# A change to a kernel

A Trainium2 kernel in Tile. Each change is traced through the code before it is run; then its result is given, and at the end why.

## The inputs

From the reference program:

~~~python
D_MODEL = 1024
BATCH = 1
SEQ = 256
DEPTH = 2
HEAD_DIM = 64
N_HEAD_SLOTS = D_MODEL // HEAD_DIM
MIX_WIDTH = N_HEAD_SLOTS * HEAD_DIM
HEADS_PER_MIXER = N_HEAD_SLOTS // 2
KV_HEADS = 2
GROUP = HEADS_PER_MIXER // KV_HEADS
HQ = HEADS_PER_MIXER * HEAD_DIM
KVW = KV_HEADS * HEAD_DIM
Q_BLOCK = 128
NSA_CMP_LEN = 32
NSA_CMP_STRIDE = 16
NSA_SEL_LEN = 64
NSA_SEL_TOP = 8
NSA_WINDOW = 512
NSA_FORCE = 1e4
SWA_WINDOW = 128
MOBA_BLOCK = 256
MOBA_TOP = 3
MOBA_Q_CHUNK = 32
REL_BUCKETS = 32
REL_MAX_DIST = 128
D_FF = ((8 * D_MODEL // 3 + 255) // 256) * 256
RMS_EPS = 1e-6
NEG = -1e30
AB_WIDTH = HQ + 6 * KVW + 3 * HEADS_PER_MIXER + HQ + 2 * KVW
CD_WIDTH = HQ + 2 * KVW + 3 * HQ
N_EVEN = (DEPTH + 1) // 2
N_ODD = DEPTH // 2
ATTN_HEADS = 8
ATTN_WIDTH = ATTN_HEADS * HEAD_DIM
GLA_HEADS = 4
GLA_DK = 64
GLA_DV = 128
GLA_K_WIDTH = GLA_HEADS * GLA_DK
GLA_V_WIDTH = GLA_HEADS * GLA_DV
GLA_GATE_RANK = 16
GLA_TAU = 16.0
GLA_CHUNK = 64
ROPE_THETA = 500000.0
def setup_inputs(seed=0):
    out = dict(first_inputs(seed))
    for name, value in second_inputs(seed + 1).items():
        if name != "x":
            out[name + "_2"] = value
    return out
def setup_inputs(seed=0):
    import zlib
    import numpy as np
    out = dict(_drawn_inputs(seed))
    spreads = {}
    factors = {'swa_sinks': 3.789}
    for name, (base, spread) in spreads.items():
        noise = np.random.default_rng([zlib.crc32(name.encode()), seed]).standard_normal(out[name].shape)
        drawn = base * np.exp(spread * noise) if base else spread * noise
        out[name] = __import__('jax').numpy.asarray(drawn.astype(out[name].dtype))
    for name, factor in factors.items():
        out[name] = (out[name] * factor).astype(out[name].dtype)
    return out
~~~

## The kernel

This version passes the check below. Parts that the changes do not touch are left out, as marked.

~~~python
import math
from contextlib import ExitStack
import numpy as np
import concourse.bass as bass
from concourse import mybir
import concourse._compat as _compat
def _warn_once_fixed(msg, *args, **kwargs):
    pass
_compat.warn_once_per_call_stack = _warn_once_fixed
_compat.log.warn_once_per_call_stack = _warn_once_fixed
F32 = mybir.dt.float32
F32R = mybir.dt.float32r
# ... lines 13 to 19 left out
P = 128
D = 1024
# ... lines 22 to 26 left out
INV8 = 0.125
# ... lines 28 to 53 left out
def _add(name, a):
    a = np.asarray(a, np.float32)
    full = np.zeros((P, a.shape[1]), np.float32)
# ... lines 57 to 115 left out
def _gateup(wg, wu):
    a = wg.reshape(2, 4, P, NU, 256)
# ... lines 118 to 120 left out
def _narrow(w):
# ... lines 122 to 127 stand in the diff
        pool = lambda name, bufs, **k: ctx.enter_context(tc.tile_pool(name=name, bufs=bufs, **k))
        self.cst = pool("cst", 1)
        self.raw = pool("raw", 2)
        self.whi = pool("whi", 4)
        self.wlo = pool("wlo", 4)
        self.h4 = pool("h4", 2)
        self.bs = pool("bs", 3)
        self.sm = pool("sm", 2)
        self.psY = [pool(f"psY{t}", 2, space=PSUM) for t in range(2)]
        self.psG = pool("psG", 2, space=PSUM)
        self.psT = pool("psT", 2, space=PSUM)
        self.dram = pool("dram", 1, space=DRAM)
        self.units = {}
        self.silu = None
    def pool(self, name):
        return self.tc.tile_pool(name=name, bufs=1, reuse_waits="tile")
    def w(self, name, shape, dt=F32, bufs=1):
        return self.ph.tile(list(shape), dt, name=name, tag=name, bufs=bufs)
# ... lines 146 to 148 left out
        return self.bs.tile(list(shape), F32, name=name, tag="junk")
    def small(self, name, shape, bufs=2):
        return self.sm.tile(list(shape), F32, name=name, tag=name, bufs=bufs)
    def tps(self, shape, name="pt"):
        return self.psT.tile(list(shape), F32, name=name, tag="pt")
# ... lines 154 to 165 left out
    def unit(self, src, shape, phase=False):
        nc = self.nc
        n = int(np.prod(shape))
        if phase:
            raw, hi, lo = self.w("draw", [P, 2048], F32, 2), *self.pair("d", [P, 2048], 2)
        else:
            raw = self.raw.tile([P, 2048], F32, name="raw", tag="raw")
            hi = self.whi.tile([P, 2048], F32R, name="whi", tag="whi")
            lo = self.wlo.tile([P, 2048], F32R, name="wlo", tag="wlo")
        nc.sync.dma_start(raw[:, :n], src)
        nc.scalar.activation(hi[:, :n], raw[:, :n], AF.Copy)
        nc.vector.tensor_sub(lo[:, :n], raw[:, :n], hi[:, :n].bitcast(F32))
        r = lambda x: x[:, :n].rearrange("p (k c) -> p k c", k=shape[0])
        return r(hi), r(lo)
# ... lines 180 to 185 left out
        return [(hi, lo)]
# ... lines 187 to 193 stand in the diff
        return self.units[key]
    def mm3(self, out, hT, k, wu, kk, start, stop, cs=None):
        hi, lo = hT[:2]
        wh, wl = wu
        wh, wl = (wh[:, kk], wl[:, kk]) if cs is None else (wh[:, kk, cs], wl[:, kk, cs])
        mm = self.nc.tensor.matmul
        mm(out, hi[:, k], wh, start=start, stop=False)
        mm(out, hi[:, k], wl, start=False, stop=False)
        mm(out, lo[:, k], wh, start=False, stop=stop)
    def proj(self, hT, W, ncol=512):
# ... lines 204 to 211 stand in the diff
        self.nc.scalar.activation(out, ps, AF.Copy, scale=scale)
    def rstd(self, v, n, tag):
# ... lines 214 to 217 left out
        nc.vector.tensor_scalar(y, a, -1.0, float(0x5F1FFFF9), op0=OP.mult, op1=OP.add)
        y = tl[:, 1]
        e = 1 + 3.1e-7
        for it, (c1, c0) in enumerate(((-0.703952253, 0.703952253 * 2.38924456), (-0.5 * e, 1.5 * e))):
# ... lines 222 to 231 left out
    def split(self, ps, hi, lo, scale=1.0):
        nc = self.nc
        nc.scalar.activation(hi, ps, AF.Copy, scale=scale)
        if isinstance(scale, float) and scale == 1.0:
            nc.vector.tensor_sub(lo, ps, hi.bitcast(F32))
        else:
            nc.vector.scalar_tensor_tensor(lo, ps, scale, hi.bitcast(F32), op0=OP.mult, op1=OP.subtract)
    def split_bd(self, ps, hi, lo, scale):
        sc = self.cap(scale)
        for half in range(2):
# ... lines 242 to 244 left out
    def meansq(self, src, tag):
# ... lines 246 to 250 left out
        v = self.small(f"v{tag}", [P, 1])
        nc.vector.scalar_tensor_tensor(v, acc[:, 0:1], EPS, acc[:, 1:2], op0=OP.add, op1=OP.add)
        return v
    def transposes(self, blocks, name="pt"):
        pt = self.tps([P, len(blocks), P], name)
        for k, b in enumerate(blocks):
            self.nc.tensor.transpose(pt[:, k], b, self.ident)
        return pt
    def pre_norm(self, t, m):
        nc = self.nc
        x = self.x[t]
        halves = [x[:, :512], x[:, 512:]]
# ... lines 263 to 268 stand in the diff
                src = self.junk("xn")
# ... lines 270 to 272 left out
            if m < 4:
                ht = self.junk("ht", [P, 4, P])
                s = self.scol[m][:, g * 4:g * 4 + 4]
                for k in range(4):
                    nc.scalar.activation(hi[:, g * 4 + k], pt[:, k], AF.Identity, scale=a[:, k:k + 1],
                                         bias=s[:, k:k + 1])
                    nc.vector.tensor_scalar(ht[:, k], pt[:, k], a[:, k:k + 1], s[:, k:k + 1],
                                            op0=OP.mult, op1=OP.add)
                nc.vector.tensor_sub(lo[:, g * 4:g * 4 + 4], ht, hi[:, g * 4:g * 4 + 4].bitcast(F32))
            else:
                for k in range(4):
                    self.split(pt[:, k], hi[:, g * 4 + k], lo[:, g * 4 + k], a[:, k:k + 1])
        if m >= 4:
# ... lines 286 to 291 stand in the diff
        x = self.x[t]
        yg = []
        for c in range(2):
            u = self.junk("yg")
            nc.vector.tensor_mul(u, y[c], self.gw[m][:, c * 512:c * 512 + 512])
            yg.append(u)
        r = self.rstd(v, 1, f"y{t}")
        for c in range(2):
            cs = slice(c * 512, c * 512 + 512)
            nc.vector.scalar_tensor_tensor(x[:, cs], yg[c], r, x[:, cs], op0=OP.mult, op1=OP.add)
            if m == self.upto - 1:
                nc.sync.dma_start(self.out[t * P:(t + 1) * P, cs], x[:, cs])
    def mod_chunk(self, m, ch, pool=None):
# ... lines 305 to 319 left out
        pt = self.tps([P, 512], "pm")
        if ch < 4:
# ... lines 322 to 326 left out
            else:
                t = self.small("msc", [P, 4])
                nc.vector.scalar_tensor_tensor(t, pt[:, :4], 1.0, self.col(f"bsc{m}")[:, o:o + 4],
                                               op0=OP.add, op1=OP.add)
                nc.vector.tensor_mul(self.acol[m][:, o:o + 4], t, self.col(f"nw{m}")[:, o:o + 4])
        else:
            o = (ch - 4) * 512
            if ch == 4:
# ... lines 335 to 340 left out
            nc.vector.tensor_mul(gw, gw, b)
# ... lines 342 to 347 stand in the diff
        nc.scalar.dma_start(tab, self.i["rel"])
# ... lines 349 to 351 left out
        pt = self.tps([P, 512], "pe")
# ... lines 353 to 357 left out
        self.big = [p.tile([P, 8, 256], F32, name=f"big{b}") for b, p in enumerate(self.bigp)]
        for b in range(2):
# ... lines 360 to 362 left out
            for k in range(4):
# ... lines 364 to 370 stand in the diff
        for n, (a, b) in enumerate(((q[0], k[0]), (q[0], k[1]), (q[1], k[0]))):
            nc.tensor.matmul(s, a, b[:, :, :nk], start=(n == 0), stop=(n == 2))
        pr = self.w(f"pr{t}", [P, 2, nk], F32, 2)
        st = self.small(f"st{t}", [P, 3, 2], 4)
        for half in range(2):
            nc.vector.tensor_tensor_reduce(pr[:, half], s[:, half], bias_of(half), -1.0,
                                           1e30 if sink is None else sink[half],
# ... lines 378 to 414 stand in the diff
            if r is None:
                nc.vector.tensor_mul(g, sg, pg[:, 256:])
            else:
                nc.vector.scalar_tensor_tensor(g, pg[:, 256:], r, sg, op0=OP.mult, op1=OP.mult)
            pt = self.transposes([g[:, k * P:(k + 1) * P] for k in range(2)], "pgt")
            gT = self.pair("g", [P, 2, P], 2)
            self.split(pt, *gT)
# ... lines 422 to 428 stand in the diff
            for t in range(2):
                for u, wu, wd in W:
                    tile(u, t, wu, wd)
# ... lines 432 to 442 stand in the diff
        nsink = self.w("nsink", [P, 8])
        nc.vector.tensor_scalar_mul(nsink, sink, -1.0)
        wg = self.small_unit(self.i["abg"], 24)
# ... lines 446 to 452 stand in the diff
        heads = lambda z, j: z.rearrange("p (a j) d -> p a j d", a=2)[:, :, j]
        stats = lambda z, j: z.rearrange("p (a j) -> p a j", a=2)[:, :, j]
        big = self.big
        def keys(n, pt, t):
# ... lines 457 to 479 stand in the diff
                    pt = ptk[:, 2 * i:2 * i + 2]
                    nc.vector.tensor_copy(k2[i][0:64, :, t * P:(t + 1) * P], pt[0:64])
                    if t == 0:
                        nc.vector.tensor_copy(k2[i][64:128, :, 0:P - 1], pt[64:128, :, 1:])
# ... lines 484 to 510 stand in the diff
                if b == 0:
                    nc.vector.tensor_mul(heads(oa[t], j), o, f)
                else:
                    for half in range(2):
# ... lines 515 to 561 stand in the diff
            kp = self.junk("kp", [P, 16, 2, 15])
            for g in range(2):
                for w in (0, 8):
                    src = k2[i][:, g, 2 * w:2 * w + 240].rearrange("p (n i) -> p i n", i=16)
# ... lines 566 to 570 left out
                                 stop=(l == 15))
# ... lines 572 to 577 stand in the diff
        half = self.cap("half")
        for g in range(2):
            self.split(pt[:, g * 15:g * 15 + 15], kc[0][:, g, :15], kc[1][:, g, :15], half[:, g:g + 1])
        for z in kc:
# ... lines 582 to 588 stand in the diff
    def nsa_cmp(self, t, q, gate, oa):
        nc = self.nc
        nb = 15 if t else 7
        kc, vbd = self.cmp
        s = self.yps(t, [P, 2, 4, 16], "psc")
        for j in range(4):
            for n, (a, b) in enumerate(((0, 0), (0, 1), (1, 0))):
# ... lines 596 to 598 left out
        nc.vector.tensor_add(z, s.rearrange("p a j n -> p (a j) n")[:, :, :nb],
                             self.big[0][:, :, (31 if t else 159)::16])
        mx = self.small("mxc", [P, 8])
        nc.vector.tensor_reduce(mx, z, axis=AX.X, op=OP.max)
        nc.vector.tensor_sub(z, z, mx.unsqueeze(2).broadcast_to([P, 8, nb]))
        pc = self.pcmp
        nc.scalar.activation(pc[:, :, :nb], z, AF.Exp)
        f = self.small("fc", [P, 8])
        nc.vector.tensor_reduce(f, pc[:, :, :nb], axis=AX.X, op=OP.add)
        nc.vector.reciprocal(f, f)
# ... lines 609 to 623 stand in the diff
        vd = [self.w(f"vd{t}", [P, 4, P]) for t in range(2)]
        oa = [self.w(f"oa{t}", [P, 8, 64]) for t in range(2)]
        ob = [self.w(f"ob{t}", [P, 8, 64]) for t in range(2)]
        flat = lambda z: z.rearrange("p h d -> p (h d)")
# ... lines 628 to 673 stand in the diff
        z = self.yps(t, [P, n, 2, P], "pz")
        for kt in range(n):
            for m, (a, b) in enumerate(((0, 0), (0, 1), (1, 0))):
                nc.tensor.matmul(z[:, kt], kd[kt][a], q[b], start=(kt + m == 0), stop=(m == 2), skip_group_check=True)
        sp = self.w(f"sp{t}", [P, n, 2, P])
        nc.scalar.activation(sp, z, AF.Abs)
        nc.scalar.activation(sp, sp, AF.Exp, scale=-1.0)
        nc.scalar.activation(sp, sp, AF.Ln, bias=1.0)
        nc.vector.scalar_tensor_tensor(sp, z, 0.0, sp, op0=OP.max, op1=OP.add)
        strict = lambda x: nc.gpsimd.affine_select(out=x, in_=x, pattern=[[0, 2], [1, P]], compare_op=OP.is_gt,
                                                   fill=0.0, base=0, channel_multiplier=-1)
# ... lines 685 to 690 stand in the diff
            for x in (hi, lo):
                nc.tensor.matmul(z[:, 0], self.nr[:, 1], x[:, 1], start=False, stop=(x is lo), skip_group_check=True)
# ... lines 693 to 705 stand in the diff
        gb = self.col(f"glab{l}")
# ... lines 707 to 710 left out
        gain = {}
        for n, tag in (("an", "macc"), ("gn", "gb")):
            gain[n] = self.bs.tile([P, 512], F32, name=n, tag=tag, bufs=1)
            nc.scalar.dma_start(gain[n], self.row_bcast(f"{n}{l}"))
        wl = self.small_unit(self.i["hylow"][l], 16)
        av = [self.w(f"av{t}", [P, 4, P]) for t in range(2)]
        gv = [self.w(f"gv{t}", [P, 4, P]) for t in range(2)]
        sg = [self.w(f"sgr{t}", [P, 512]) for t in range(2)]
        oa = [self.w(f"oa{t}", [P, 8, 64]) for t in range(2)]
        ob = [self.w(f"ob{t}", [P, 4, P]) for t in range(2)]
# ... lines 721 to 742 stand in the diff
            q[t, j] = self.pair(f"q{t}", [P, P], 2)
            ts = slice(t * P, t * P + P)
# ... lines 745 to 778 stand in the diff
        rp = self.cap("rope")[:, t * 32:t * 32 + 32]
        b = lambda c, n: c.unsqueeze(1).broadcast_to([P, 4, n])
        m = [self.small(f"rp{i}", [P, 4, 16]) for i in range(2)]
# ... lines 782 to 785 left out
    def gla_prep(self, t, st, hT, wl, wgu, gb):
# ... lines 787 to 789 left out
        pt = self.transposes([st[:, j * P:(j + 1) * P] for j in range(4)])
        for half in range(2):
            nc.scalar.activation(q[:, :, half], pt[:, :2], AF.Copy, scale=self.cap("half8")[:, half:half + 1])
        nc.vector.tensor_copy(k, pt[:, 2:])
        pr = self.junk("gpr", [P, 4, 64])
        nc.vector.scalar_tensor_tensor(pr.rearrange("p h d -> p (h d)"), st[:, :256], INV8, st[:, 256:],
# ... lines 796 to 802 stand in the diff
        nc.tensor.transpose(pt, gl, self.ident)
# ... lines 804 to 813 left out
        nc.scalar.activation(a, a, AF.Exp, scale=-1.0)
# ... lines 815 to 830 left out
    def gla_levels(self, t, gla):
        nc = self.nc
        g = gla[t]
# ... lines 834 to 837 left out
        for lv in range(1, 8):
            w, hf = 1 << lv, 1 << (lv - 1)
            n = P // w
            blk = lambda z: z.rearrange("p c (n w) -> p c n w", w=w)
# ... lines 842 to 854 stand in the diff
            pp = self.tps([P, 4, 64], "pgp")
            for p in range(2):
                nc.tensor.matmul(pp[:, 2 * p:2 * p + 2], X[:, p], Y[:, p], start=True, stop=True)
            if lv == 7:
                nc.vector.tensor_copy(at[0:64, :, 64:], pp[0:64])
# ... lines 860 to 865 stand in the diff
                nc.tensor.matmul(pp[:, 2 * p:2 * p + 2], gla[0]["x"][:, p], g["x"][:, p], start=True, stop=True)
            g["ax"] = self.w("gax", [P, 4, P])
            nc.scalar.activation(g["ax"], pp, AF.Copy)
    def gla_out(self, t, gla, gv, sg, ob):
        nc = self.nc
        o = self.yps(t, [P, 4, P], "pgo")
        for h in range(4):
            if t:
                nc.tensor.matmul(o[:, h], gla[1]["ax"][:, h], gv[0][:, h], start=(h == 0), stop=False,
                                 skip_group_check=True)
            nc.tensor.matmul(o[:, h], gla[t]["at"][:, h], gv[t][:, h], start=(t == 0 and h == 0), stop=True,
                             skip_group_check=True)
        ss = self.small("ss4", [P, 4])
        for h in range(4):
            junk = self.junk("sqj")
            nc.scalar.activation(junk[:, :P], o[:, h], AF.Square, accum_out=ss[:, h:h + 1])
        nc.vector.tensor_scalar(ss, ss, 1.0 / 128.0, EPS, op0=OP.mult, op1=OP.add)
        r = self.rstd(ss, 4, f"g{t}")
        nc.vector.tensor_mul(ob, o, r.unsqueeze(2).broadcast_to([P, 4, P]))
        ob = ob.rearrange("p h d -> p (h d)")
        nc.vector.tensor_mul(ob, ob, sg)
# ... lines 887 to 895 stand in the diff
        self.cols = self.cst.tile([P, NCOL], F32, name="cols")
        nc.sync.dma_start(self.cols, self.i["cols"])
        self.x = []
        for t in range(2):
            x = self.cst.tile([P, D], F32, name=f"x{t}")
            nc.scalar.dma_start(x, self.i["x"][t * P:(t + 1) * P, :])
            self.x.append(x)
# ... lines 903 to 910 left out
        big = [ExitStack(), ExitStack()]
        self.bigp = [b.enter_context(self.pool(f"big{k}")) for k, b in enumerate(big)]
        with self.pool("boot") as boot, self.tc.tile_pool(name="bootraw", bufs=4, reuse_waits="tile") as br:
# ... lines 914 to 924 stand in the diff
            if m in (0, 2):
                big[1 - m // 2].close()
        for b in big:
            b.close()
# ... lines 929 to 961 stand in the diff
def _layout(g):
    a = {n: np.asarray(v) for n, v in g.items()}
# ... lines 964 to 995 left out
    cmp = lambda v: v.reshape(16, 2, 64, 64).transpose(1, 2, 0, 3).reshape(P, 16, 64)
    r["wk"], r["wv"] = cmp(a["nsa_cmp_wk"][0]), cmp(a["nsa_cmp_wv"][0])
    w = a["w_in_cd"][0]
    parts = [v.reshape(D, 4, P) for v in (pairs(w[:, :512]), w[:, 768:1280], w[:, 1280:1792], w[:, 1792:])]
# ... lines 1000 to 1003 left out
    for v in w:
        parts = [z.reshape(D, 4, P) for z in (v[:, :512], v[:, 512:1024], v[:, 1024:1536], v[:, 2048:2560])]
# ... lines 1006 to 1017 left out
def kernel(**inputs):
# ... lines 1019 to 1022 left out
    arrays, ins = {}, {}
    for name, a in _layout(inputs).items():
        arrays[f"in_{name}"] = a
        ins[name] = nc.dram_tensor(f"in_{name}", a.shape, mybir.dt.from_np(a.dtype), kind="ExternalInput").ap()
# ... lines 1027 to 1031 left out
~~~

## The check

Each version is built for the chip and then run in the instruction-level simulator with its race detector on. The run must end, and the outputs must be finite and agree with the reference within bounds. A version can fail by a data race, a semaphore race, a deadlock, NaN or inf, wrong values, a read of memory that it has not written, or a refusal by the build. The simulator fills memory that was never written with NaN and refuses most reads of bytes that still belong to an earlier tile. Tile gives a tile its slot at its first write; tiles of one tag take their slots in the order in which the code first writes them, while other ready work may be reordered; a deadlock over slots is found when the kernel is built. The race detector takes semaphore waits and drains, with what follows from them, as order. Queue order serves between TensorE's matmuls and transposes, except in the row-tile case below; on another engine it does not order a compute instruction's write after an earlier compute instruction's read, whatever the distance. It also counts as data races, when nothing orders them, two engines on one PSUM bank and 32-partition quadrant, reads included; two matmuls from different row tiles of one tiling mode into one bank and quadrant; and two Pool instructions in which different Q7 cores both read or both write the same 16 partitions, the cores being counted from each operand's start partition. A wait on an engine's compute instruction covers its earlier compute instructions. Most reads of SBUF or PSUM bytes last written under another tensor's name are refused, padding included.

## Change 1, to the kernel above

~~~diff
--- before.py
+++ after.py
@@ -122,6 +122,58 @@
     return w.reshape(8, P, -1).transpose(1, 0, 2).reshape(P, -1)
 def _col(v):
     return v.reshape(-1, P).T
+def exhaust(gen):
+    for _ in gen:
+        pass
+def weave(*lanes):
+    lanes = list(lanes)
+    while lanes:
+        lanes = [g for g in lanes if next(g, exhaust) is not exhaust]
+def delayed(n, gen):
+    for _ in range(n):
+        yield
+    yield from gen
+def chain(makers):
+    prev = None
+    for make in makers:
+        g = make()
+        next(g)
+        if prev:
+            exhaust(prev)
+        yield
+        next(g)
+        yield
+        prev = g
+    exhaust(prev)
+class Dense:
+    def __init__(self, fetch, items):
+        self.items = [(key, weights, gen) for key, weights, gen in items]
+        self.fetch, self.done = fetch, set()
+        self.lane = self.steps()
+    def steps(self):
+        keys = []
+        for _, w, _ in self.items:
+            if w is not None and w not in keys:
+                keys.append(w)
+        prev = None
+        if keys:
+            self.fetch(*keys[0])
+        for key, w, gen in self.items:
+            if w in keys[:-1]:
+                self.fetch(*keys[keys.index(w) + 1])
+            next(gen)
+            yield
+            if prev:
+                exhaust(prev[1])
+                self.done.add(prev[0])
+            next(gen)
+            yield
+            prev = key, gen
+        exhaust(prev[1])
+        self.done.add(prev[0])
+    def need(self, key):
+        while key not in self.done:
+            next(self.lane, None)
 class Builder:
     def __init__(self, ctx, tc, ins, out, upto=8):
         self.tc, self.nc, self.i, self.out, self.upto = tc, tc.nc, ins, out, upto
@@ -187,7 +239,9 @@
     def fetch(self, name, u=None):
         key = (name, u)
         if key not in self.units:
-            if u is None:
+            if name.startswith("wo"):
+                self.units[key] = [self.unit(self.i[name][n], (2, 1024)) for n in range(4)]
+            elif u is None:
                 self.units[key] = [self.unit(self.i[name], (8, 256))]
             else:
                 self.units[key] = [self.unit(self.i[name][2 * u + h], (4, 512)) for h in range(2)]
@@ -204,8 +258,17 @@
         pg = self.psG.tile([P, 512], F32, name="pg", tag="pg")[:, :ncol]
         per = 8 // len(W)
         for k in range(8):
+            if k == 4:
+                yield
             self.mm3(pg, hT, k, W[k // per], k % per, k == 0, k == 7)
         return pg
+    def proj_now(self, *a):
+        g = self.proj(*a)
+        while True:
+            try:
+                next(g)
+            except StopIteration as e:
+                return e.value
     def evac(self, out, ps, hT=None, scale=1.0):
         if hT is not None and hT[2] is not None:
             scale = hT[2]
@@ -263,6 +326,7 @@
         hi, lo = self.hpair()
         if m < 4:
             r = self.rstd(self.meansq(halves, "x"), 1, f"x{t}")
+            yield
         for g in range(2):
             src = halves[g]
             if m < 4:
@@ -286,6 +350,13 @@
             r = self.rstd(self.meansq(halves, "x"), 1, f"x{t}")
             return hi, lo, r
         return hi, lo, None
+    def pre_norm_now(self, t, m):
+        g = self.pre_norm(t, m)
+        while True:
+            try:
+                next(g)
+            except StopIteration as e:
+                return e.value
     def post_norm(self, t, m, y):
         nc = self.nc
         v = self.meansq(y, "y")
@@ -342,6 +413,11 @@
     def load_gw(self, m):
         self.gw[m] = self.bs.tile([P, D], F32, name="gw", tag="gw", bufs=1)
         self.nc.scalar.dma_start(self.gw[m], self.row_bcast(f"pw{m}"))
+    def mod_lane(self, chunks):
+        for m, ch in chunks:
+            self.mod_chunk(m, ch)
+            for _ in range(3):
+                yield
     def bias_tables(self, boot):
         nc = self.nc
         tab = boot.tile([32, 16], F32, name="tab")
@@ -364,7 +440,7 @@
                 pt = self.tps([P, 2, 256], "pflip")
                 nc.tensor.matmul(pt, self.cap("flip"), m[:, 2 * k:2 * k + 2], start=True, stop=True)
                 nc.scalar.activation(self.big[b][:, 2 * k:2 * k + 2], pt, AF.Copy)
-    def attn_pair(self, t, q, k, v_of, bias_of, sink=None):
+    def attn_pair(self, t, q, k, v_of, bias_of, end, sink=None):
         nc = self.nc
         nk = (t + 1) * P
         s = self.yps(t, [P, 2, nk], "ps")
@@ -378,37 +454,46 @@
                                            op0=OP.add, op1=OP.min, accum_out=st[:, 0, half:half + 1])
             nc.scalar.activation(pr[:, half], pr[:, half], AF.Exp, scale=-1.0, bias=st[:, 0, half:half + 1],
                                  accum_out=st[:, 1, half:half + 1])
+        yield
         nb = 2 * (t + 1)
         pt = self.transposes([pr[:, b // (t + 1), (b % (t + 1)) * P:(b % (t + 1) + 1) * P] for b in range(nb)], "ppt")
         ps = self.w(f"pts{t}", [P, nb, P], F32, 2)
         nc.scalar.activation(ps, pt, AF.Copy)
+        yield
         o = self.yps(t, [P, 2, 64], "po")
         for half in range(2):
             for kt in range(t + 1):
                 nc.tensor.matmul(o[:, half], ps[:, half * (t + 1) + kt], v_of(kt, half),
                                  start=(half + kt == 0), stop=(kt == t), skip_group_check=True)
-        return o, st
+        end(o, st)
     def normalise(self, out, o, st):
         nc = self.nc
         nc.vector.reciprocal(st[:, 2], st[:, 1])
         nc.vector.tensor_mul(out, o, st[:, 2].unsqueeze(2).broadcast_to([P, 2, 64]))
-    def out_proj(self, t, parts, W):
+    def finish(self, t, m, parts, nxt):
+        W = self.fetch(f"wo{m // 2}")
         hT = self.hpair()
         for g in range(2):
             pt = self.transposes([parts[g][:, k * P:(k + 1) * P] for k in range(4)])
             self.split(pt, hT[0][:, g * 4:g * 4 + 4], hT[1][:, g * 4:g * 4 + 4])
+        yield
         y = [self.yps(t, [P, 512], f"y{c}") for c in range(2)]
         order = [(k, c) for c in range(2) for k in range(8)] if t == 0 else [(k, c) for k in range(8) for c in range(2)]
-        for k, c in order:
+        for n, (k, c) in enumerate(order):
             self.mm3(y[c], hT, k, W[k // 2], k % 2, k == 0, k == 7, slice(c * 512, c * 512 + 512))
-        return y
+            if n % 4 == 3:
+                yield
+        self.post_norm(t, m, y)
+        yield
+        if m < self.upto - 1:
+            nxt[t] = yield from self.pre_norm(t, m + 1)
     def ffn(self, m, hT, hook=None):
         nc = self.nc
         wi, wo = f"fi{m // 2}", f"fo{m // 2}"
         y = [[self.yps(t, [P, 512], f"y{t}{c}") for c in range(2)] for t in range(2)]
         def tile(u, t, W, Wd):
             r = hT[t][2]
-            pg = self.proj(hT[t], W)
+            pg = self.proj_now(hT[t], W)
             sg = self.w("sg", [P, 256], F32, 2)
             self.silu = nc.scalar.activation(sg, pg[:, :256], AF.Silu, scale=1.0 if r is None else r)
             g = self.w("g", [P, 256], F32, 2)
@@ -422,7 +507,7 @@
             for c, k in ((0, 0), (0, 1), (1, 0), (1, 1)):
                 self.mm3(y[t][c], gT, k, Wd, k, u == 0 and k == 0, u == NU - 1 and k == 1,
                          slice(c * 512, c * 512 + 512))
-        nxt = []
+        nxt = [None, None]
         groups = [(0, 1)] + [(u,) for u in range(2, NU - 2)] + [(NU - 2, NU - 1)]
         for us in groups:
             W = [(u, self.fetch(wi, u), self.unit(self.i[wo][u], (2, 1024), True)) for u in us]
@@ -432,11 +517,11 @@
                 if us[-1] == NU - 1:
                     self.post_norm(t, m, y[t])
                     if m < self.upto - 1:
-                        nxt.append(self.pre_norm(t, m + 1))
+                        nxt[t] = self.pre_norm_now(t, m + 1)
             if hook:
                 hook(us[-1])
         return nxt
-    def mixer_ab(self, hT, after):
+    def mixer_ab(self, hT, m):
         nc = self.nc
         sink = self.w("sink", [P, 8])
         nc.scalar.dma_start(sink, self.row_bcast("sink"))
@@ -446,7 +531,7 @@
         kbd = {n: self.pair(f"bd{n}", [P, 2, 256]) for n in "swb"}
         k2 = [self.w(f"k2{i}", [P, 2, 256]) for i in range(2)]
         vt = [self.w(f"vt{t}", [P, 3, P]) for t in range(2)]
-        gate, qa, qb = [None, None], [None, None], [None, None]
+        gate, qa, qb = [None, None], [None, None], {}
         oa = [self.w(f"oa{t}", [P, 8, 64]) for t in range(2)]
         ob = [self.w(f"ob{t}", [P, 8, 64]) for t in range(2)]
         flat = lambda z: z.rearrange("p h d -> p (h d)")
@@ -457,23 +542,34 @@
             ts = slice(t * P, t * P + P)
             self.split_bd(pt, kbd[n][0][:, :, ts], kbd[n][1][:, :, ts], "half")
         def project(u, t):
-            pg = self.proj(hT[t], self.fetch("abi", u))
-            st = self.w("st", [P, 512])
-            self.evac(st, pg)
+            pg = yield from self.proj(hT[t], self.fetch("abi", u))
+            st = self.w("st", [P, 512], F32, 2)
             if u == 0:
-                nc.gpsimd.tensor_copy(vt[t][:, 0], st[:, 128:256])
-                nc.gpsimd.tensor_copy(vt[t][:, 1], st[:, 384:512])
-                pt = self.transposes([st[:, 0:128], st[:, 256:384]])
+                blocks = lambda z: z.rearrange("p (n c) -> p n c", c=P)
+                self.evac(blocks(st[:, :256]), blocks(pg)[:, 0::2])
+                self.evac(vt[t][:, 0:2], blocks(pg)[:, 1::2])
+                yield
+                pt = self.transposes([st[:, 0:128], st[:, 128:256]])
                 keys("s", pt[:, 0], t)
                 keys("w", pt[:, 1], t)
             elif u == 1:
+                self.evac(st, pg)
+                yield
                 qa[t] = self.pair("qa", [P, 4, P], 2)
                 self.split(self.transposes([st[:, j * P:(j + 1) * P] for j in range(4)]), *qa[t], INV8)
+                pg = self.proj_now(hT[t], wg, 24)
+                e = self.small("ge", [P, 24])
+                nc.scalar.activation(e, pg, AF.Exp, scale=-1.0)
+                nc.vector.tensor_scalar_add(e, e, 1.0)
+                gate[t] = self.small(f"gate{t}", [P, 8, 3], 1)
+                nc.vector.reciprocal(gate[t].rearrange("p h b -> p (h b)"), e)
             else:
-                nc.gpsimd.tensor_copy(vt[t][:, 2], st[:, 384:512])
+                self.evac(st[:, :384], pg[:, :384])
+                self.evac(vt[t][:, 2], pg[:, 384:])
                 dup = self.junk("dup", [P, 4, 2, 64])
                 nc.gpsimd.tensor_copy(dup, st[:, :256].rearrange("p (g d) -> p g d", g=4).unsqueeze(2)
                                       .broadcast_to([P, 4, 2, 64]))
+                yield
                 keys("b", self.transposes([st[:, 256:384]])[:, 0], t)
                 ptk = self.transposes([dup[:, g].rearrange("p a d -> p (a d)") for g in range(4)])
                 for i in range(2):
@@ -484,27 +580,16 @@
                     else:
                         nc.vector.tensor_copy(k2[i][64:128, :, P - 1:255], pt[64:128])
         def project_qb(c, t):
-            pg = self.proj(hT[t], self.fetch(f"abq{c}"), 256)
-            st = self.w("st", [P, 512])
+            pg = yield from self.proj(hT[t], self.fetch(f"abq{c}"), 256)
+            st = self.w("st", [P, 512], F32, 2)
             self.evac(st[:, :256], pg)
-            if qb[t] is None:
-                qb[t] = {}
+            yield
             q = self.pair("qb", [P, 2, P], 3)
             self.split(self.transposes([st[:, j * P:(j + 1) * P] for j in range(2)]), *q, INV8)
             for j in range(2):
-                qb[t][2 * c + j] = [z[:, j] for z in q]
-        def gates(t):
-            pg = self.proj(hT[t], wg, 24)
-            e = self.small("ge", [P, 24])
-            nc.scalar.activation(e, pg, AF.Exp, scale=-1.0)
-            nc.vector.tensor_scalar_add(e, e, 1.0)
-            gate[t] = self.small(f"gate{t}", [P, 8, 3], 1)
-            nc.vector.reciprocal(gate[t].rearrange("p h b -> p (h b)"), e)
-        def full(t, b):
-            for j in range(4):
-                o, st = self.attn_pair(t, [z[:, j] for z in qa[t]], kbd["sw"[b]],
-                                       lambda kt, half: vt[kt][:, b, half * 64:half * 64 + 64],
-                                       lambda half: big[0][:, half * 4 + j, (0 if t else P):256])
+                qb[t, 2 * c + j] = [z[:, j] for z in q]
+        def full(t, b, j):
+            def end(o, st):
                 nc.vector.reciprocal(st[:, 2], st[:, 1])
                 nc.vector.tensor_mul(st[:, 2], st[:, 2], stats(gate[t][:, :, 1 + b], j))
                 f = st[:, 2].unsqueeze(2).broadcast_to([P, 2, 64])
@@ -515,47 +600,48 @@
                         h = half * 4 + j
                         nc.vector.scalar_tensor_tensor(oa[t][:, h], o[:, half], st[:, 2, half:half + 1], oa[t][:, h],
                                                        op0=OP.mult, op1=OP.add)
+            def make():
+                dense.need((1, t))
+                return self.attn_pair(t, [z[:, j] for z in qa[t]], kbd["sw"[b]],
+                                      lambda kt, half: vt[kt][:, b, half * 64:half * 64 + 64],
+                                      lambda half: big[0][:, half * 4 + j, (0 if t else P):256], end)
+            return make
         def window(t, j):
-            o, st = self.attn_pair(t, qb[t][j], kbd["b"],
-                                   lambda kt, half: vt[kt][:, 2, half * 64:half * 64 + 64],
-                                   lambda half: big[1][:, half * 4 + j, (0 if t else P):256],
-                                   [nsink[:, half * 4 + j:half * 4 + j + 1] for half in range(2)])
-            es = self.small("es", [P, 2])
-            nc.vector.tensor_add(es, st[:, 0], stats(sink, j))
-            nc.scalar.activation(es, es, AF.Exp)
-            nc.vector.tensor_add(st[:, 1], es, st[:, 1])
-            self.normalise(heads(ob[t], j), o, st)
-        for u, t in ((0, 0), (1, 0), (0, 1), (1, 1)):
-            project(u, t)
-            if u == 1:
-                gates(t)
-        self.fetch("abi", 2)
-        full(0, 0)
-        full(0, 1)
-        for t in range(2):
-            project(2, t)
-        self.fetch("abq0")
-        full(1, 0)
-        full(1, 1)
-        self.nsa_compress(k2)
-        for t in range(2):
-            project_qb(0, t)
-        self.fetch("abq1")
-        for t in range(2):
-            self.nsa_cmp(t, qa[t], gate[t], oa[t])
-        for j in range(2):
-            for t in range(2):
-                window(t, j)
-        for t in range(2):
-            project_qb(1, t)
-        for t in range(2):
-            for j in range(2, 4):
-                window(t, j)
-            after(t, [flat(oa[t]), flat(ob[t])])
+            def end(o, st):
+                es = self.small("es", [P, 2])
+                nc.vector.tensor_add(es, st[:, 0], stats(sink, j))
+                nc.scalar.activation(es, es, AF.Exp)
+                nc.vector.tensor_add(st[:, 1], es, st[:, 1])
+                self.normalise(heads(ob[t], j), o, st)
+            def make():
+                dense.need((f"q{j // 2}", t))
+                return self.attn_pair(t, qb[t, j], kbd["b"],
+                                      lambda kt, half: vt[kt][:, 2, half * 64:half * 64 + 64],
+                                      lambda half: big[1][:, half * 4 + j, (0 if t else P):256], end,
+                                      [nsink[:, half * 4 + j:half * 4 + j + 1] for half in range(2)])
+            return make
+        def compressed(t):
+            def make():
+                dense.need("cmp")
+                return self.nsa_cmp(t, qa[t], gate[t], oa[t])
+            return make
+        def lane(t):
+            yield from chain([full(t, b, j) for b in range(2) for j in range(4)] + [compressed(t)]
+                             + [window(t, j) for j in range(4)])
+            yield from self.finish(t, m, [flat(oa[t]), flat(ob[t])], nxt)
+        nxt = [None, None]
+        items = [((u, t), ("abi", u), project(u, t)) for t in range(2) for u in range(2)]
+        items += [((2, t), ("abi", 2), project(2, t)) for t in range(2)]
+        items += [("cmp", None, self.nsa_compress(k2))]
+        items += [((f"q{c}", t), (f"abq{c}", None), project_qb(c, t)) for c in range(2) for t in range(2)]
+        dense = Dense(self.fetch, items + [("end", (f"wo{m // 2}", None), iter((0, 0)))])
+        weave(lane(0), delayed(6, lane(1)), dense.lane, self.mod_lane([(0, 4), (0, 5)] + [(1, ch) for ch in range(4)]))
+        return nxt
     def nsa_compress(self, k2):
         nc = self.nc
         pe = self.col("pe")
         ct = []
+        yield
         for i in range(2):
             cw = self.w("cmpw", [P, 16, 64])
             nc.scalar.dma_start(cw, self.i["wk" if i == 0 else "wv"])
@@ -572,6 +658,7 @@
             o = self.w(f"ckv{i}", [30, 2, 64])
             nc.vector.tensor_copy(o, pt[:30].unsqueeze(1).broadcast_to([30, 2, 64]))
             ct.append(o)
+            yield
         pt = self.tps([P, 30], "pkc")
         nc.tensor.transpose(pt, ct[0].rearrange("p a d -> p (a d)"), self.ident[:30, :30])
         kc = self.pair("kc", [P, 2, 16])
@@ -582,7 +669,7 @@
             nc.vector.tensor_scalar_mul(z[:, :, 15:16], half.unsqueeze(2), 0.0)
         vr = self.tps([P, 64], "pvr")
         nc.tensor.matmul(vr, self.cap("rep", 30), ct[1][:, 0], start=True, stop=True)
-        vbd = self.w("vbd", [P, 8, 64])
+        vbd = self.w("cmpw", [P, 8, 64])
         nc.vector.tensor_mul(vbd, vr.unsqueeze(1).broadcast_to([P, 8, 64]),
                              self.cap("hmask").unsqueeze(2).broadcast_to([P, 8, 64]))
         self.cmp = kc, vbd
@@ -609,15 +696,17 @@
         if t == 0:
             nc.vector.tensor_scalar_mul(f, f, self.cap("valid"))
         nc.vector.tensor_mul(f, f, gate[:, :, 0])
+        yield
         pt = self.transposes([pc.rearrange("p h n -> p (h n)")], "ppc")
         pcT = self.junk("pcT", [P, P])
         nc.scalar.activation(pcT, pt[:, 0], AF.Copy)
+        yield
         o = self.yps(t, [P, 8, 64], "poc")
         nc.tensor.matmul(o, pcT, vbd, start=True, stop=True)
         tmp = self.junk("otmp", [P, 8, 64])
         nc.vector.tensor_mul(tmp, o, f.unsqueeze(2).broadcast_to([P, 8, 64]))
         nc.vector.tensor_add(oa, oa, tmp)
-    def mixer_cd(self, hT, after):
+    def mixer_cd(self, hT, m):
         nc = self.nc
         kbd = self.pair("bd", [P, 2, 256])
         vc = [self.w(f"vc{t}", [P, P]) for t in range(2)]
@@ -628,46 +717,54 @@
         heads = lambda z, j: z.rearrange("p (a j) d -> p a j d", a=2)[:, :, j]
         qc, qd, kd = {}, {}, {}
         def keys(t):
-            pg = self.proj(hT[t], self.fetch("cdk"), 256)
+            pg = yield from self.proj(hT[t], self.fetch("cdk"), 256)
             st = self.w("st", [P, 384], F32, 2)
             self.evac(st[:, :128], pg[:, :128])
             self.evac(vc[t], pg[:, 128:])
+            yield
             ts = slice(t * P, t * P + P)
             self.split_bd(self.transposes([st[:, :128]])[:, 0], kbd[0][:, :, ts], kbd[1][:, :, ts], "half")
         def project(j, t):
-            pg = self.proj(hT[t], self.fetch("cdi", j))
+            pg = yield from self.proj(hT[t], self.fetch("cdi", j))
             st = self.w("st", [P, 384], F32, 2)
             self.evac(st, pg[:, :384])
             self.evac(vd[t][:, j], pg[:, 384:])
+            yield
             pt = self.transposes([st[:, k * P:(k + 1) * P] for k in range(3)])
             qc[t, j], qd[t, j], kd[t, j] = (self.pair(f"qc{t}", [P, P], 2), self.pair(f"qd{t}", [P, 2, P], 2),
                                             self.pair(f"kd{t}", [P, P], 2))
+            self.split(pt[:, 0], *qc[t, j], INV8)
             self.split_bd(pt[:, 1], *qd[t, j], "half8")
             self.split(pt[:, 2], *kd[t, j])
-            self.split(pt[:, 0], *qc[t, j], INV8)
         def moba(t, j):
-            o, st = self.attn_pair(t, qc[t, j], kbd, lambda kt, half: vc[kt][:, half * 64:half * 64 + 64],
-                                   lambda half: self.big[0][:, half * 4 + j, (0 if t else P):256])
-            self.normalise(heads(oa[t], j), o, st)
-        def attend(j):
-            for t in range(2):
-                self.stick(t, qd[t, j], [kd[kt, j] for kt in range(t + 1)], [vd[kt][:, j] for kt in range(t + 1)],
-                           ob[t][:, 2 * j:2 * j + 2])
-                moba(t, j)
+            return self.attn_pair(t, qc[t, j], kbd, lambda kt, half: vc[kt][:, half * 64:half * 64 + 64],
+                                  lambda half: self.big[0][:, half * 4 + j, (0 if t else P):256],
+                                  lambda o, st: self.normalise(heads(oa[t], j), o, st))
+        def lane(t):
+            for j in range(4):
+                dense.need((j, t))
+                a = moba(t, j)
+                b = self.stick(t, qd[t, j], [kd[kt, j] for kt in range(t + 1)], [vd[kt][:, j] for kt in range(t + 1)],
+                               ob[t][:, 2 * j:2 * j + 2])
+                next(a)
+                next(b)
+                yield
+                next(a)
+                yield
+                exhaust(a)
+                yield
+                next(b)
+                yield
+                exhaust(b)
+            yield from self.finish(t, m, [flat(oa[t]), flat(ob[t])], nxt)
+        nxt = [None, None]
+        items = []
         for t in range(2):
-            keys(t)
-            project(0, t)
-        for j in range(1, 4):
-            self.fetch("cdi", j)
-            attend(j - 1)
-            for t in range(2):
-                project(j, t)
-        j = 3
-        for t in range(2):
-            self.stick(t, qd[t, j], [kd[kt, j] for kt in range(t + 1)], [vd[kt][:, j] for kt in range(t + 1)],
-                       ob[t][:, 2 * j:2 * j + 2])
-            moba(t, j)
-            after(t, [flat(oa[t]), flat(ob[t])])
+            items += [(("k", t), ("cdk", None), keys(t)), ((0, t), ("cdi", 0), project(0, t))]
+        items += [((j, t), ("cdi", j), project(j, t)) for j in range(1, 4) for t in range(2)]
+        dense = Dense(self.fetch, items + [("end", (f"wo{m // 2}", None), iter((0, 0)))])
+        weave(lane(0), delayed(3, lane(1)), dense.lane, self.mod_lane([(2, 4), (2, 5)]))
+        return nxt
     def stick(self, t, q, kd, vd, out):
         nc = self.nc
         n = t + 1
@@ -685,6 +782,7 @@
         strict(sp[:, t])
         hi, lo = self.pair(f"sp{t}", [P, n, 2, P])
         self.split(sp, hi, lo)
+        yield
         for x in (hi, lo):
             nc.tensor.matmul(z, self.nr[:, 0], x, start=False, stop=(t == 0 and x is lo), skip_group_check=True)
         if t:
@@ -693,13 +791,14 @@
         w = self.w(f"sw{t}", [P, n, 2, P])
         nc.scalar.activation(w, z, AF.Exp)
         strict(w[:, t])
+        yield
         o = self.yps(t, [P, 2, 64], "pos")
         for half in range(2):
             for kt in range(n):
                 nc.tensor.matmul(o[:, half], w[:, kt, half], vd[kt][:, half * 64:half * 64 + 64],
                                  start=(half + kt == 0), stop=(kt == n - 1), skip_group_check=True)
         nc.scalar.activation(out, o, AF.Copy)
-    def mixer_hybrid(self, l, hT, after):
+    def mixer_hybrid(self, l, hT, m):
         nc = self.nc
         wgu = self.w("wgu", [16, 256])
         nc.scalar.dma_start(wgu, self.i["gup"][l])
@@ -721,22 +820,27 @@
         flat = lambda z: z.rearrange("p h d -> p (h d)")
         dil = self.cap("dil")
         gla, q, k = [None, None], {}, {}
+        def project_gate(t):
+            pg = yield from self.proj(hT[t], self.fetch("hyi", l * 6 + 1))
+            self.silu = nc.scalar.activation(sg[t], pg, AF.Silu, scale=hT[t][2])
+            yield
+            if t:
+                table.append(self.exp_set())
+            nc.vector.tensor_mul(sg[t], sg[t], gain["gn"])
         def project_gla(t):
-            pg = self.proj(hT[t], self.fetch("hyi", l * 6))
+            pg = yield from self.proj(hT[t], self.fetch("hyi", l * 6))
             st = self.w("st", [P, 512], F32, 2)
             self.evac(st, pg, hT[t])
+            yield
             gla[t] = self.gla_prep(t, st, hT[t], wl, wgu, gb)
-        def project_gate(t):
-            pg = self.proj(hT[t], self.fetch("hyi", l * 6 + 1))
-            self.silu = nc.scalar.activation(sg[t], pg, AF.Silu, scale=hT[t][2])
-            nc.vector.tensor_mul(sg[t], sg[t], gain["gn"])
         def project(j, t):
-            pg = self.proj(hT[t], self.fetch("hyi", l * 6 + 2 + j))
+            pg = yield from self.proj(hT[t], self.fetch("hyi", l * 6 + 2 + j))
             st = self.w("st", [P, 512], F32, 2)
             self.evac(st[:, :256], pg[:, :256], hT[t])
             self.evac(av[t][:, j], pg[:, 256:384], hT[t])
             self.evac(gv[t][:, j], pg[:, 384:], hT[t])
             self.rope(t, st[:, :256])
+            yield
             pt = self.transposes([st[:, i * P:(i + 1) * P] for i in range(2)])
             if t == 0:
                 k[j] = self.pair("kbd", [P, 2, 256], 2)
@@ -745,34 +849,37 @@
             self.split(pt[:, 0], *q[t, j], INV8)
             self.split_bd(pt[:, 1], k[j][0][:, :, ts], k[j][1][:, :, ts], "half")
         def dilated(t, j):
-            o, st = self.attn_pair(t, q[t, j], k[j], lambda kt, half: av[kt][:, j, half * 64:half * 64 + 64],
-                                   lambda half: dil[:, (0 if t else P):256])
-            self.normalise(oa[t][:, 2 * j:2 * j + 2], o, st)
-        def finish(t):
+            def make():
+                dense.need((j, t))
+                return self.attn_pair(t, q[t, j], k[j], lambda kt, half: av[kt][:, j, half * 64:half * 64 + 64],
+                                      lambda half: dil[:, (0 if t else P):256],
+                                      lambda o, st: self.normalise(oa[t][:, 2 * j:2 * j + 2], o, st))
+            return make
+        def levels(t):
+            dense.need(("gla", t))
+            yield from self.gla_levels(t, gla)
+        def lane(t):
+            yield from chain([dilated(t, j) for j in range(4)])
+            exhaust(lev[t])
+            self.gla_out(t, gla, gv, sg[t], ob[t])
             s1 = self.small("s1", [P, 1])
             junk = self.junk("sqj")
             nc.scalar.activation(junk, flat(oa[t]), AF.Square, accum_out=s1)
             nc.vector.tensor_scalar(s1, s1, 1.0 / 512.0, EPS, op0=OP.mult, op1=OP.add)
             r = self.rstd(s1, 1, f"a{t}")
             nc.vector.scalar_tensor_tensor(flat(oa[t]), flat(oa[t]), r, gain["an"], op0=OP.mult, op1=OP.mult)
-            after(t, [flat(oa[t]), flat(ob[t])])
-        for u, t in ((0, 0), (1, 0), (0, 1), (1, 1)):
-            (project_gate if u else project_gla)(t)
-        self.fetch("hyi", l * 6 + 2)
+            yield
+            yield from self.finish(t, m, [flat(oa[t]), flat(ob[t])], nxt)
+        nxt, table = [None, None], []
+        items = []
         for t in range(2):
-            self.gla_levels(t, gla)
-            project(0, 0) if t == 0 else None
-        project(0, 1)
-        for j in range(1, 4):
-            self.fetch("hyi", l * 6 + 2 + j)
-            for t in range(2):
-                dilated(t, j - 1)
-            for t in range(2):
-                project(j, t)
-        for t in range(2):
-            self.gla_out(t, gla, gv, sg[t], ob[t])
-            dilated(t, 3)
-            finish(t)
+            items += [(("gate", t), ("hyi", l * 6 + 1), project_gate(t)), (("gla", t), ("hyi", l * 6), project_gla(t))]
+        items += [((j, t), ("hyi", l * 6 + 2 + j), project(j, t)) for j in range(4) for t in range(2)]
+        dense = Dense(self.fetch, items + [("end", (f"wo{m // 2}", None), iter((0, 0)))])
+        lev = [levels(t) for t in range(2)]
+        dense.need(("gla", 1))
+        weave(lane(0), delayed(3, lane(1)), dense.lane, *lev)
+        return nxt
     def rope(self, t, st):
         nc = self.nc
         x = st.rearrange("p (h d) -> p h d", h=4)[:, :, 0:16]
@@ -796,7 +903,7 @@
                                        op0=OP.mult, op1=OP.mult)
         dg = self.small(f"gdg{t}", [P, 4], 1)
         nc.vector.tensor_reduce(dg, pr, axis=AX.X, op=OP.add)
-        pg = self.proj(hT, wl, 16)
+        pg = self.proj_now(hT, wl, 16)
         gl = self.small("glow", [P, 16])
         self.evac(gl, pg, hT)
         pt = self.tps([16, P], "pgl")
@@ -842,13 +949,13 @@
             lo = lambda z: blk(z)[:, :, :, :hf]
             up = lambda z: blk(z)[:, :, :, hf:]
             ref = blk(B)[:, :, :, hf - 1:hf].broadcast_to([P, 2, n, hf])
-            E = self.w("gD", [P, 2, P])
+            E = self.w("gD", [P, 2, P], F32, 2)
             nc.vector.tensor_sub(lo(E), ref, lo(B))
             nc.vector.tensor_sub(up(E), up(B), ref)
             nc.scalar.activation(E, E, AF.Exp, scale=1.0 / 16.0)
-            X = self.w("gX", [P, 2, P])
+            X = self.w("gX", [P, 2, P], F32, 2)
             nc.vector.tensor_mul(X, E, k)
-            Y = self.w("gY", [P, 2, 2, 64])
+            Y = self.w("gY", [P, 2, 2, 64], F32, 2)
             for p in range(2):
                 nc.vector.tensor_mul(Y[:, p].rearrange("p a (n c) -> p a n c", n=n), up(q[:, p]),
                                      up(E)[:, p].unsqueeze(1).broadcast_to([P, 2, n, hf]))
@@ -860,6 +967,7 @@
             else:
                 nc.vector.copy_predicated(up(at), self.masks[:, lv - 1].rearrange("p h (n c) -> p h n c", n=n),
                                           pp.rearrange("p h (n c) -> p h n c", n=n))
+            yield
         if t:
             pp = self.tps([P, 4, P], "pgc")
             for p in range(2):
@@ -887,9 +995,11 @@
     def exp_set(self):
         ins = self.nc.scalar.preload_act_table_set("natural_log_exp_and_others")
         if self.silu is not None:
-            self.tc.add_manual_dep(ins.ins, self.silu.ins.name,
-                                   mybir.DependencyInfo(mybir.DependencyClass.NoSync, mybir.DependencyReason.DATA),
-                                   reason="table order")
+            self.after(ins, self.silu)
+        return ins
+    def after(self, a, b):
+        self.tc.add_manual_dep(a.ins, b.ins.name, mybir.DependencyInfo(mybir.DependencyClass.NoSync,
+                                                                       mybir.DependencyReason.DATA), reason="order")
     def run(self):
         nc = self.nc
         self.gw = {}
@@ -914,11 +1024,11 @@
             for ch in (2, 3, 0, 1):
                 self.mod_chunk(0, ch, br)
             self.bias_tables(boot)
-        hT = [self.pre_norm(t, 0) for t in range(2)]
+        hT = [self.pre_norm_now(t, 0) for t in range(2)]
         for m in range(self.upto):
             if m >= 4:
                 self.load_gw(m)
-            if m % 2 == 0:
+            if m in (0, 2):
                 self.exp_set()
             with self.pool(f"ph{m}") as self.ph:
                 hT = self.sublayer(m, hT)
@@ -929,33 +1039,15 @@
     def sublayer(self, m, hT):
         if m % 2:
             hook = None
-            if m == 1:
-                chunks = [(2, ch) for ch in range(6)] + [(3, ch) for ch in range(4)]
+            if m < 4:
+                chunks = [(m, 4), (m, 5)] + ([(2, ch) for ch in range(4)] + [(3, ch) for ch in range(4)] if m == 1 else [])
                 hook = lambda u: [self.mod_chunk(*chunks.pop(0)) for _ in range(2 if u == 1 else 1) if chunks]
             return self.ffn(m, hT, hook)
-        nxt, wout = [], []
-        def after(t, parts):
-            if t == 0:
-                wout.extend(self.unit(self.i[f"wo{m // 2}"][u], (2, 1024)) for u in range(4))
-                if m == 0:
-                    for ch in range(4, 6):
-                        self.mod_chunk(0, ch)
-                    for ch in range(4):
-                        self.mod_chunk(1, ch)
-            y = self.out_proj(t, parts, wout)
-            self.post_norm(t, m, y)
-            if m < self.upto - 1:
-                nxt.append(self.pre_norm(t, m + 1))
-            if t and m < 4:
-                for ch in (4, 5):
-                    self.mod_chunk(m + 1, ch)
         if m == 0:
-            self.mixer_ab(hT, after)
-        elif m == 2:
-            self.mixer_cd(hT, after)
-        else:
-            self.mixer_hybrid((m - 4) // 2, hT, after)
-        return nxt
+            return self.mixer_ab(hT, m)
+        if m == 2:
+            return self.mixer_cd(hT, m)
+        return self.mixer_hybrid((m - 4) // 2, hT, m)
 def _program(tc, ins, out, upto=8):
     with ExitStack() as ctx:
         Builder(ctx, tc, ins, out, upto).run()
~~~

### Trace

1. Hunks in order.
 - New drivers `exhaust`, `weave`, `delayed`, `chain`, `Dense`. `fetch` handles `wo*` as four units (tags raw/whi/wlo).
 - `proj` becomes a generator split at k=4 (psG `pg`). `pre_norm` gains a yield; `mod_lane` is added.
 - `attn_pair` splits into three phases and takes `end`. `out_proj` becomes `finish`.
 - `ffn` uses the `_now` forms.
 - `mixer_ab`: `st` goes to 2 buffers, v is evacuated straight into `vt`, gates move into the u=1 tail, `qb` is keyed by (t, j).
 - `nsa_compress` and `nsa_cmp` gain yields; `vbd` takes tag `cmpw`.
 - `mixer_cd`, `stick`, `mixer_hybrid` become lanes. gD/gX/gY go to 2 buffers. `exp_set` is reordered; `sublayer` moves modulation chunks.

2. Generator protocol. `Dense.steps` runs item i to its first yield at step 2i+1, to its second at 2i+2, and its tail at 2i+4, after the next item's first half. `project` yields at k=4 and after evacuation, then has a tail: two nexts and an exhaust. `iter((0, 0))` supplies two nexts. `nsa_compress` has a bare `yield` before it touches `k2`, so the tail of project(2,1), which writes `k2`, is emitted first. Every key given to `need` exists in the items, so no Python loop spins.

3. psG. Can `pg` need three slots? In the tail of project(1,t), `proj_now(hT[t], wg, 24)` opens a bank while the next item's half-done `pg` is live. The tail's own earlier `pg` was evacuated before its second yield. That makes two of two.

4. psY[t]. In `chain` the order is s(n+1), then o(n). s is last read by the score reduction in phase 1, so o finds a bank. In the cd lane, s and z take both banks; `po` reuses s's bank and `pos` comes after `w` has read z. `finish` takes two banks once the lane's attention is exhausted. Each lane has its own pool. Every `tps` tile printed is consumed without a yield between, so no `pt` is held by a paused generator.

5. Prefetch against weight slots. At item (1,0) of mixer_ab, `fetch` asks for abi 2 while abi0 and abi1 hold all four whi slots, and abi0 is still needed by (0,1). Does this lock? The write of abi2 waits for matmuls emitted later, but those need only abi0, hT[1] and a `pg` bank. `need((1,0))` returns after step 6, which already emits the second half of (0,1), before any `mod_chunk`. So no raw or `pt` queue stands between them. cd (1+2+2 units) and hybrid have the same shape and clear the same way. The last of the four `wo` units waits for abq1's last read by (q1,1); its bank comes from `pg` of (q0,1), whose evacuation was emitted before the `wo` fetch. The slots free themselves.

6. `qb` has 3 buffers for four pairs. Round 1 ends at step 7, so round r ends at step 6+r. The q(1,1) tail is step 24, in round 18. The slot of q(0,0) is freed by the score matmuls of window(0,0) and window(0,1), rounds 19 and 21. So the fourth pair is blocked at first, holding one `pt` bank. Those scores need psY[0], `pr0` and `st0`. The `pr0` slots come from older pairs, whose transposes precede the blocked `pt`, and the other `pt` bank still turns. Only one pair blocks, so this drains.

7. `self.pcmp` is one tile for both t, now written in phase 1 and transposed in phase 2. Does lane 1 overwrite lane 0's values? Compressed is maker 8: lane 0 writes in round 17 and transposes in round 18. Lane 1, delayed 6, writes in round 23. The order t=0 then t=1 also keeps columns 7 to 14 from going stale for t=0.

8. cd tags with 2 buffers. Lane 0 phase 1 falls in rounds 1, 5, 9, 13; lane 1 in 4, 8, 12, 16. After the pulls by `need`, the tail of (2,0) falls in round 8, (2,1) in 10, (3,0) in 12 and (3,1) in 14. `kd0` of j=0 is last read by lane 1 in round 4, and of j=1 in round 8, each before the third and fourth allocations.

9. Hybrid `kbd`, 2 buffers. k[2] is allocated in round 5, when `need((2,0))` pulls; dilated(1,0) read k[0] in round 4. k[3] comes in round 7; dilated(1,1) read k[1] in round 6. `q{t}` follows the same rounds. gD, gX and gY are dead at each level's yield. Lane t calls `exhaust(lev[t])` before `gla_out`.

10. hT slots. F0 (finish) reuses hT[0], whose last reader q(1,0) is emitted. In mixer_ab F1 falls in round 33 and takes hT[1]'s slot; N0 in round 34 follows F0's last matmul, and N1 follows F1. Two stay live. The old order F0, N0, F1, N1 could not run as strict rotation, since N0 lives on, so any freed slot serves.

11. Modulation. mixer_ab emits (0,4) and (0,5) in rounds 1 and 4 and (1,0..3) by round 16; `post_norm` follows finish at round 27. cd emits (2,4) and (2,5) by round 4, with finish at round 17. In ffn m=1, NU=11 gives nine groups and ten hook pops for ten chunks. (1,4) and (1,5) go first; (2,0..3) precede the last group. m=3 pops its two at u=1.

12. Operands. `blocks(pg)[:, 0::2]` selects columns 0 and 256, the keys; `1::2` selects the values: [P,2,128] on both sides, ScalarE reading PSUM, legal. GpSimd's `dup` reads only SBUF `st`. `vbd` is written over all [P,8,64] before its matmul, after both `cmpw` tiles are dead.

13. Table order. `exp_set` after the gate's Silu depends on an earlier instruction; Silu already followed that preload in the passing code, so the preload does not select the function.

14. Space. `st` adds 2 KiB in ab and `vbd` returns its 2 KiB. The hybrid phase adds 3 KiB. The full total rests on left-out lines, so it stays open.

15. Weighing. No fault was found on any path. The riskiest new access is the early fourth `qb` pair, closed by the scores in rounds 19 and 21 needing nothing behind it; next is shared `pcmp`, closed by `delayed(6, lane(1))`. The remaining doubt is space and slot scheduling in unseen lines. The forecast is that the version passes.

Verdict before the run: it passes the check (chance of passing: 80 in 100).

### Result

The version passed the check.

## Why change 1 passed

A near version read memory that it had not written, or went out of bounds:

~~~text
RuntimeError: Attempt to read data for sbuf tensor k20_368 (id: 74) accessed memory that's potentially conflicting with
  - mrev1_228 (line 436, 
~~~

From that version to this one:

~~~diff
--- before.py
+++ after.py
@@ -642,4 +642,5 @@
         pe = self.col("pe")
         ct = []
+        yield
         for i in range(2):
             cw = self.w("cmpw", [P, 16, 64])
~~~

The easiest place to break is `k2`, which passes between two paused generators. `Dense.steps` runs `next(gen)` on a new item before `exhaust(prev[1])`. So the first part of `nsa_compress` is emitted ahead of the tail of `project(2, 1)`, and that tail writes the t = 1 columns of `k2`.

The bare `yield` after `ct = []` leaves that first part without any access to `k2`. The second `next(gen)` comes after `exhaust(prev[1])`, so the i = 0 reads follow the copies. The order in which accesses are emitted is what Tile tracks as dependence.

Without the line, the first `next(gen)` runs the whole i = 0 pass. Its slice `2 * w:2 * w + 240` covers columns 0 to 239 for w = 0 and 16 to 255 for w = 8, while only the t = 0 copies exist. For partitions 0 to 63 these end at column 127. The message names the read of `k20`, the i = 0 tile, and bytes still credited to `mrev1`, likely an earlier tile at the same address; its allocation is not printed. The deciding rule comes from the code's emission order, and the message confirms it.

The trace in hindsight. The forecast was right. Step 2 decided it: "`nsa_compress` has a bare `yield` before it touches `k2`" is exactly the line that the near version lacks. The recounted schedule agrees: `project(2, 1)` is item 5 from zero, its tail falls in step 14, and `nsa_compress` first reads `k2` later in that same step.

Step 15 named the early `qb` pair and `pcmp` as riskiest instead of this line. Step 14 left space open, step 13 and the slot rotation in step 10 leaned on unseen code; the pass settles space and slot deadlock for this build, and nothing about the chip.

To carry over. When straight code becomes generators whose driver starts the next item before finishing the previous one, check for each item what its part before the first yield reads, and whether the previous item's tail still has to write it.
